# A change to a kernel

A Trainium2 kernel in Tile. Each change is traced through the code before it is run; then its result is given, and at the end why.

## The inputs

From the reference program:

~~~python
D_MODEL = 2048
BATCH = 1
SEQ = 256
DEPTH = 2
GRID_W = 64
CTX_LEN = 256
N_EVEN = (DEPTH + 1) // 2
N_ODD = DEPTH // 2
EPS = 1e-6
HY_WIDTH = D_MODEL // 2
HY_ORDER = 2
HY_SHORT = 3
HY_BANDS = 16
HY_EMB = 2 * HY_BANDS + 1
HY_FFN = 64
HY_TARGET = 1e-2
HY_FAST_PCT = 0.3
HY_SLOW_PCT = 1.5
S5_WIDTH = D_MODEL // 2
S5_GROUP = 16
S5_GROUPS = S5_WIDTH // S5_GROUP
S5_STATE = 64
S5_DT_MIN = 1e-3
S5_DT_MAX = 1e-1
EVEN_IN = (HY_ORDER + 2) * HY_WIDTH + 2 * S5_WIDTH
EVEN_MIX = HY_WIDTH + S5_WIDTH
DA_HEAD = 64
DA_HEADS = D_MODEL // (2 * DA_HEAD)
DA_QK = DA_HEADS * 2 * DA_HEAD
DA_V = DA_HEADS * 2 * DA_HEAD
ODD_IN = 2 * DA_QK + 2 * DA_V
Q_BLOCK = 128
ROPE_BASE = 10000.0
kernel_name = 'hybrid_hyena_s5_diffattn_dit'
~~~

The reference program's inputs, by name, type and shape:

~~~text
x: float32 [1, 256, 2048]
c: float32 [1, 2048]
ctx: float32 [1, 256, 2048]
c_ctx: float32 [2048]
mod_w: float32 [2, 2048, 6144]
mod_b: float32 [2, 6144]
norm_w: float32 [2, 2048]
ev_in_w: float32 [1, 2048, 6144]
ev_out_w: float32 [1, 2048, 2048]
hy_conv_w: float32 [1, 3, 3072]
hy_conv_b: float32 [1, 3072]
hy_w1: float32 [1, 33, 64]
hy_b1: float32 [1, 64]
hy_w2: float32 [1, 64, 64]
hy_b2: float32 [1, 64]
hy_w3: float32 [1, 64, 4096]
hy_b3: float32 [1, 4096]
hy_freq: float32 [1, 2, 64]
hy_skip: float32 [1, 2, 1024]
s5_a_re: float32 [1, 2, 64, 64]
s5_a_im: float32 [1, 2, 64, 64]
s5_log_dt: float32 [1, 2, 64]
s5_b_re: float32 [1, 2, 64, 64, 16]
s5_b_im: float32 [1, 2, 64, 64, 16]
s5_c_re: float32 [1, 2, 64, 16, 64]
s5_c_im: float32 [1, 2, 64, 16, 64]
s5_d: float32 [1, 1024]
s5_glu_w: float32 [1, 1024, 1024]
s5_glu_b: float32 [1, 1024]
od_in_w: float32 [1, 2048, 8192]
od_out_w: float32 [1, 2048, 2048]
da_q_norm: float32 [1, 64]
da_k_norm: float32 [1, 64]
da_lq1: float32 [1, 64]
da_lk1: float32 [1, 64]
da_lq2: float32 [1, 64]
da_lk2: float32 [1, 64]
da_subln: float32 [1, 128]
~~~

## The kernel

This version passes the check below. Parts that the changes do not touch are left out, as marked.

~~~python
import math
from contextlib import ExitStack, nullcontext
import numpy as np
import concourse.bass as bass
import concourse.tile as tile
from concourse import mybir
from concourse._compat import with_exitstack
F32 = mybir.dt.float32
F32R = mybir.dt.float32r
I32 = mybir.dt.int32
AF = mybir.ActivationFunctionType
ALU = mybir.AluOpType
MULT, ADD, SUB = ALU.mult, ALU.add, ALU.subtract
D = 2048
N = 256
EPS = 1e-6
LAM_INIT = 0.8 - 0.6 * math.exp(-0.3)
INV2PI = 0.15915494309189535
PI_A, PI_B, PI_C = 6.28125, 1.9350051879882812e-3, 3.0199159819567528e-7
LOG2E = 1.4426950408889634
LN2A, LN2B = 0.693359375, -2.12194440054690583e-4
MAGIC = 12582912.0
PI_LO = 3.1415925
def split12(x):
    x = np.asarray(x, np.float64)
    m, e = np.frexp(x)
    hi = np.ldexp(np.rint(m * 4096.0), e - 12)
    return np.stack([hi, x - hi], axis=1).astype(np.float32)
def constants():
# ... lines 30 to 51 left out
    for h, p in enumerate((pos // 64, pos % 64)):
        a = p.astype(np.float32)[:, None] * fr[None, :]
        for q in range(2):
            s = slice(h * 32 + q * 16, h * 32 + q * 16 + 16)
            cos[:, s] = np.cos(a)
            sin[:, s] = np.sin(a) * (1 if q else -1)
# ... lines 58 to 60 left out
    return {
        "pick": pick,
        "ident": np.eye(128, dtype=np.float32),
        "dft": np.ascontiguousarray(dft, np.float32),
        "idft": np.ascontiguousarray(idft, np.float32),
# ... lines 66 to 69 left out
class K:
    def __init__(self, tc, pool, psum):
        self.tc, self.nc, self.pools, self.psum, self.n = tc, tc.nc, [pool], psum, 0
    def t(self, shape, tag, dt=F32, bufs=1):
        self.n += 1
        return self.pools[-1].tile(list(shape), dt, name=f"{tag}_{self.n}", tag=tag, bufs=bufs)
    def m(self, shape, tag, dt=F32, bufs=1):
        self.n += 1
        return self.pools[0].tile(list(shape), dt, name=f"{tag}_{self.n}", tag=tag, bufs=bufs)
    def e(self, shape, tag, dt=F32, bufs=1):
        self.n += 1
        return self.pools[1].tile(list(shape), dt, name=f"{tag}_{self.n}", tag=tag, bufs=bufs)
    def bank(self, tag, shape=(128, 512)):
        self.n += 1
        return self.psum.tile(list(shape), F32, name=f"ps_{tag}_{self.n}", tag=tag,
                              bufs=2)
def mm3(nc, out, lhs, rhs, start, stop):
    (lh, ll), (rh, rl) = lhs, rhs
    nc.tensor.matmul(out, lh, rh, start=start, stop=False)
    nc.tensor.matmul(out, lh, rl, start=False, stop=False)
    nc.tensor.matmul(out, ll, rh, start=False, stop=stop)
def reduce_angle(k, x, shape, tag):
    v = k.nc.vector
    n = k.t(shape, tag + "_n")
    v.tensor_scalar(n, x, INV2PI, MAGIC, op0=MULT, op1=ADD)
    v.tensor_scalar(n, n, MAGIC, None, op0=SUB)
    for c in (PI_A, PI_B, PI_C):
        v.scalar_tensor_tensor(x, n, -c, x, op0=MULT, op1=ADD)
    v.tensor_scalar(x, x, PI_LO, -PI_LO, op0=ALU.min, op1=ALU.max)
def horner(v, o, x, cs):
    v.tensor_scalar(o, x, cs[-1], 1.0, op0=MULT, op1=ADD)
    for c in cs[-2::-1]:
        v.tensor_tensor(o, o, x, op=MULT)
        v.tensor_scalar(o, o, c, 1.0, op0=MULT, op1=ADD)
# ... lines 104 to 116 left out
def rsqrt(k, x, shape, tag):
    v = k.nc.vector
    y, t = k.t(shape, tag + "y", bufs=2), k.t(shape, tag + "t", bufs=2)
    k.nc.scalar.activation(t, x, AF.Sqrt)
    v.reciprocal(y, t)
    v.tensor_tensor(t, y, y, op=MULT)
    v.tensor_tensor(t, t, x, op=MULT)
    v.tensor_scalar(t, t, -0.5, 1.5, op0=MULT, op1=ADD)
    v.tensor_tensor(y, y, t, op=MULT)
    return y
def pair(k, src, shape, th, tl, bufs, pool=None):
    f = pool or k.t
    hi = f(shape, th, F32R, bufs)
    lo = f(shape, tl, F32R, bufs)
    k.nc.scalar.copy(hi, src)
    k.nc.vector.tensor_tensor(lo, src, hi.bitcast(F32), op=SUB)
    return hi, lo
def weights(k, src, shape, first=True):
    with k.tc.high_priority() if first else nullcontext():
        raw = k.m(shape, "raw", bufs=RAW)
        k.nc.sync.dma_start(raw, src)
        return pair(k, raw, shape, "whi", "wlo", SPL, k.m)
RAW, SPL = 3, 3
STEPS_E, STEPS_H, HF = 1, 1, 2
GW = 2
E0 = 4
CUTS = (16, 24, 32, 36, 37)
SU0 = 0
BLOCKS, AHEAD = (512, 512, 512, 512), 2
def s5_params(k, A, ident, P, LS, bscr, cscr):
    nc = k.nc
    v = nc.vector
    S = [128, 64]
# ... lines 150 to 157 left out
    for i in range(2):
        src = araw[:, i][:, None, :].to_broadcast([128, 2, 64])
        v.tensor_scalar(o[:, i].rearrange("q (u p) -> q u p", u=2), src, dt, None, op0=MULT)
        v.tensor_copy(o[:, 2 + i].rearrange("q (u p) -> q u p", u=2), src)
    b = k.bank("wk")
    for i in range(4):
        nc.tensor.transpose(b[:, i * 128:(i + 1) * 128], o[:, i], ident)
    PT = k.t([128, 4, 64], "s5pt")
    bv = b.rearrange("q (i a h c) -> q i a h c", i=4, a=16, h=2)
# ... lines 167 to 191 left out
    L = k.t([128, 2, 9, 64], "s5L")
# ... lines 193 to 215 left out
    def powers(o0, n, a):
        xr, xi = L[:, 0, 1:1 + n], L[:, 1, 1:1 + n]
        yr, yi = (L[:, r, a][:, None, :].to_broadcast([128, n, 64]) for r in range(2))
        zr, zi, w = L[:, 0, o0:o0 + n], L[:, 1, o0:o0 + n], u1[:, :n]
        v.tensor_tensor(zr, xr, yr, op=MULT)
        v.tensor_tensor(w, xi, yi, op=MULT)
        v.tensor_tensor(zr, zr, w, op=SUB)
        v.tensor_tensor(zi, xr, yi, op=MULT)
        v.tensor_tensor(w, xi, yr, op=MULT)
        v.tensor_tensor(zi, zi, w, op=ADD)
# ... lines 226 to 229 left out
    for n in range(9):
        v.tensor_copy(P[:, :, 0, :, 8 - n], Lg[:, :, n, 0])
        v.tensor_copy(P[:, :, 1, :, n], Lg[:, :, n, 1])
    v.tensor_copy(LS[:, 0], L[:, 0, 8][:, None, :].to_broadcast([128, 2, 64]))
    v.tensor_copy(LS[:, 1, 0], L[:, 1, 8])
    v.tensor_scalar(LS[:, 1, 1], L[:, 1, 8], -1.0, None, op0=MULT)
    for r, nm in enumerate(("s5_c_re", "s5_c_im")):
        CT = k.t([128, 16, 64], "s5C", bufs=2)
        Cn = k.t([128, 16, 2, 64], "s5n")
        nc.scalar.dma_start(Cn[:, :, 0], A[nm][0].rearrange("d (e g) c p -> (g c) (d e) p", e=8))
        nc.scalar.copy(Cn[:, :, 1], Cn[:, :, 0])
        for q4 in range(4):
            b = k.bank("wk")
            for j in range(4):
                nc.tensor.transpose(b[:, j * 128:(j + 1) * 128], Cn[:, q4 * 4 + j].rearrange("q u p -> q (u p)"), ident)
            bv = b.rearrange("q (j h c) -> q j h c", j=4, h=2)
            for h in range(2):
                e = nc.scalar.copy if (q4 + h) % 2 else v.tensor_copy
                e(CT[64 * h:64 * h + 64, q4 * 4:q4 * 4 + 4], bv[64 * h:64 * h + 64, :, h])
        nc.sync.dma_start(cscr[:, r * 1024:r * 1024 + 1024], CT.rearrange("p a c -> p (a c)"))
    BT = []
    for r, nm in enumerate(("s5_b_re", "s5_b_im")):
        BT.append(k.t([128, 64, 16], "s5C", bufs=2))
        Bn = k.t([128, 2, 1024], "s5n")
        nc.scalar.dma_start(Bn[:, 0], A[nm][0].rearrange("d g p c -> (d g) (p c)"))
        nc.scalar.copy(Bn[:, 1], Bn[:, 0])
        for c4 in range(4):
            b = k.bank("wk")
            for j in range(4):
                nc.tensor.transpose(b[:, j * 128:(j + 1) * 128],
                                    Bn.rearrange("q u (p c) -> q (u p) c", c=16)[:, :, c4 * 4 + j], ident)
            bv = b.rearrange("q (j a h c) -> q j a h c", j=4, a=16, h=2)
            for h in range(2):
                e = nc.scalar.copy if (c4 + h) % 2 else v.tensor_copy
                e(BT[r][64 * h:64 * h + 64, :, c4 * 4:c4 * 4 + 4].rearrange("q (a c) j -> q j a c", a=16),
                  bv[64 * h:64 * h + 64, :, :, h])
    w = k.t([128, 2, 64, 16], "s5n")
    frb, fib = (f[:, :, None].to_broadcast([128, 64, 16]) for f in (fr, fi))
    v.tensor_tensor(w[:, 0], BT[1], fib, op=MULT)
    v.tensor_tensor(w[:, 1], BT[0], fib, op=MULT)
    v.tensor_tensor(BT[0], BT[0], frb, op=MULT)
    v.tensor_tensor(BT[1], BT[1], frb, op=MULT)
    v.tensor_tensor(BT[0], BT[0], w[:, 0], op=SUB)
    v.tensor_tensor(BT[1], BT[1], w[:, 1], op=ADD)
    for r in range(2):
        nc.sync.dma_start(bscr[:, r * 1024:r * 1024 + 1024], BT[r].rearrange("p a c -> p (a c)"))
def s5_load(k, scr, ct, tag="s5b"):
    x = k.t([128, 2, 2, 4, 16], tag, bufs=2)
    k.nc.sync.dma_start(x.rearrange("p r d g c -> p (r d) (g c)"),
                        scr.rearrange("p (x e y) -> p x e y", x=4, e=8)[:, :, ct])
    return x
def s5_load_u(k, uscr, ct):
    U = k.t([128, 8, 64], "s5U", bufs=2)
    b = uscr[ct * 128:ct * 128 + 128]
    k.nc.sync.dma_start(U, bass.AP(tensor=b.tensor, offset=b.offset, ap=[[64, 128], [16 * 512, 8], [1, 64]]))
    return U
def cprod(k, zr, zi, xr, xi, yr, yi, shape, negate):
    v = k.nc.vector
    t = k.t(shape, "s5t", bufs=2)
    v.tensor_tensor(zr, xr, yr, op=MULT)
    v.tensor_tensor(t, xi, yi, op=MULT)
    v.tensor_tensor(zr, zr, t, op=SUB)
    t = k.t(shape, "s5t", bufs=2)
    v.tensor_tensor(zi, xr, yi, op=MULT)
    v.tensor_tensor(t, xi, yr, op=MULT)
    if negate:
        v.scalar_tensor_tensor(zi, zi, -1.0, t, op0=MULT, op1=SUB)
    else:
        v.tensor_tensor(zi, zi, t, op=ADD)
def s5_state_in(k, P, bscr, uscr, ct, hc, W, ident):
    nc = k.nc
    v = nc.vector
    g0 = ct * 4
    B, U = s5_load(k, bscr, ct), s5_load_u(k, uscr, ct)
    for d in range(2):
        H = k.t([128, 2, 4, 16, 8], "s5HG", bufs=4)
        s0 = 1 - d
        Pr, Pi = (P[:, r, d, g0:g0 + 4, s0:s0 + 8][:, :, None, :].to_broadcast([128, 4, 16, 8]) for r in range(2))
        Br, Bi = (B[:, r, d][:, :, :, None].to_broadcast([128, 4, 16, 8]) for r in range(2))
        cprod(k, H[:, 0], H[:, 1], Br, Bi, Pr, Pi, [128, 4, 16, 8], False)
        HT = k.t([128, 2, 4, 128], "s5T", bufs=2)
        for r in range(2):
            b = k.bank("tp")
            for j in range(4):
                nc.tensor.transpose(b[:, j * 128:(j + 1) * 128], H[:, r, j].rearrange("p a b -> p (a b)"), ident)
            (nc.vector.tensor_copy if r else nc.scalar.copy)(HT[:, r].rearrange("p a b -> p (a b)"), b)
        wb = k.bank("wk", [128, 2, 4, 64])
        for r in range(2):
            for j in range(4):
                for h in range(2):
                    nc.tensor.matmul(wb[64 * h:64 * h + 64, r, j], HT[:, r, j, 64 * h:64 * h + 64], U[:, h * 4 + j],
                                     start=True, stop=True)
        for r in range(2):
            Wv = W[:, :, d, r, hc * 4:hc * 4 + 4].rearrange("p m g -> p g m")
            if d == 0:
                nc.scalar.copy(Wv[:, :, 1:65], wb[:, r])
            else:
                v.tensor_copy(Wv[:, :, 0:64], wb[:, r])
def s5_scan(k, LS, W, half, eng):
    Lh = k.t([128, 2, 2, 2, 16], "s5Lh")
    for a in range(2):
        for d in range(2):
            eng.tensor_copy(Lh[:, a, d], LS[:, a, :, d * 32 + half * 16:d * 32 + half * 16 + 16])
    def at(sf, sb, twice=False):
        b = W[:, sf]
        dims = ([[0, 2]] if twice else []) + [[(sb - sf) * 64 + 32, 2], [1, 32]]
        return bass.AP(tensor=b.tensor, offset=b.offset, ap=[list(b.ap[0])] + dims)
    eng.memset(W[:, 0, 0], 0.0)
    eng.memset(W[:, 32, 1], 0.0)
    def step(cf, cb, nf, nb):
        t = k.t([128, 2, 2, 32], "s5st", bufs=2)
        eng.tensor_tensor(t, Lh.rearrange("p a d r g -> p a d (r g)"), at(cf, cb, True), op=MULT)
        eng.tensor_tensor(t[:, 0], t[:, 0], at(nf, nb), op=ADD)
        b = t[:, 1]
        swapped = bass.AP(tensor=b.tensor, offset=b.offset + 16, ap=[list(b.ap[0]), [32, 2], [-16, 2], [1, 16]])
        eng.tensor_tensor(at(nf, nb).rearrange("p d (r g) -> p d r g", r=2),
                          t[:, 0].rearrange("p d (r g) -> p d r g", r=2), swapped, op=ADD)
    for j in range(32):
        step(j, 32 - j, j + 1, 31 - j)
    eng.tensor_copy(W[:, 64, 1], W[:, 0, 1])
    for j in range(31):
        step(32 + j, 64 - j, 33 + j, 63 - j)
def s5_out(k, P, bscr, cscr, uscr, td, ct, hc, W, ident):
    nc = k.nc
    v = nc.vector
    g0 = ct * 4
    B, C, U = s5_load(k, bscr, ct), s5_load(k, cscr, ct, "s5c"), s5_load_u(k, uscr, ct)
    Gs = []
    kb = k.bank("wk", [128, 2, 128])
    for d in range(2):
        G = k.t([128, 2, 4, 9, 16], "s5HG", bufs=4)
        Pr, Pi = (P[:, r, d, g0:g0 + 4][:, :, :, None].to_broadcast([128, 4, 9, 16]) for r in range(2))
        Cr, Ci = (C[:, r, d][:, :, None, :].to_broadcast([128, 4, 9, 16]) for r in range(2))
        cprod(k, G[:, 0], G[:, 1], Cr, Ci, Pr, Pi, [128, 4, 9, 16], True)
        Gs.append(G)
        sl = slice(1 - d, 9 - d)
        Bd = k.t([128, 2, 4, 32], "s5Bd", bufs=1)
        nc.gpsimd.memset(Bd, 0.0)
        for h in range(2):
            v.tensor_copy(Bd[64 * h:64 * h + 64, :, :, 16 * h:16 * h + 16], B[64 * h:64 * h + 64, :, d])
        for r in range(2):
            for j in range(4):
                nc.tensor.matmul(kb[32 * j:32 * j + 32, d], Bd[:, r, j], G[:, r, j, sl], start=r == 0, stop=r == 1)
    ks = k.t([128, 15, 16], "s5ks", bufs=1)
    kv = kb.rearrange("q d (e c) -> q d e c", c=16)
    nc.scalar.copy(ks[:, 0:8], kv[:, 0])
    nc.scalar.copy(ks[:, 8:15], kv[:, 1, 1:8])
    v.tensor_tensor(ks[:, 7], ks[:, 7], kv[:, 1, 0], op=ADD)
    b = ks[:, 0]
    nc.sync.dma_start(td, bass.AP(tensor=b.tensor, offset=b.offset, ap=[list(b.ap[0]), [16, 8], [1, 128]]))
    T = k.t([128, 8, 128], "s5T", bufs=2)
    nc.sync.dma_start(T, bass.AP(tensor=td.tensor, offset=td.offset, ap=[[128, 128], [16 * 1024, 8], [1, 128]]))
    yb = k.bank("wk", [128, 4, 128])
    for j in range(4):
        for h in range(2):
            nc.tensor.matmul(yb[64 * h:64 * h + 64, j], U[:, h * 4 + j], T[:, j * 2 + h], start=True, stop=False)
        for d in range(2):
            for r in range(2):
                for h in range(2):
                    s = slice(64 * h, 64 * h + 64)
                    nc.tensor.matmul(yb[s, j], W[s, d:d + 64, d, r, hc * 4 + j], Gs[d][s, r, j, d:d + 8],
                                     start=False, stop=d == 1 and r == 1)
    ys = k.t([128, 8, 4, 16], "s5ys", bufs=1)
    nc.scalar.copy(ys, yb.rearrange("p j (r c) -> p r j c", c=16))
    ob = k.bank("tp", [128, 8, 64])
    for r in range(8):
        for h in range(2):
            s = slice(64 * h, 64 * h + 64)
            nc.tensor.matmul(ob[s, 7 - r], ys[s, r].rearrange("p a c -> p (a c)"), ident[s, s], start=True, stop=True)
    return ob
@with_exitstack
def hybrid_kernel(ctx: ExitStack, tc: tile.TileContext, A, out):
    nc = tc.nc
    v, act, pe, dma = nc.vector, nc.scalar, nc.tensor, nc.sync
    main = ctx.enter_context(tc.tile_pool(name="main", bufs=1))
    psum = ctx.enter_context(tc.tile_pool(name="psum", bufs=1, space=bass.MemoryType.PSUM))
    dram = ctx.enter_context(tc.tile_pool(name="dram", bufs=1, space=bass.MemoryType.DRAM))
    k = K(tc, main, psum)
    def phase(name):
        class Phase:
            def __enter__(s):
                s.p = tc.tile_pool(name=name, bufs=1)
                k.pools.append(s.p.__enter__())
            def __exit__(s, *a):
                k.pools.pop()
                return s.p.__exit__(*a)
        return Phase()
    uscr = dram.tile([1024, 8, 64], F32, name="uscr")
    bscr = dram.tile([128, 2048], F32, name="bscr")
    cscr = dram.tile([128, 2048], F32, name="cscr")
    kscr = dram.tile([2, 4, 128, 1024], F32, name="kscr")
    mscr = dram.tile([8, 128, 512], F32, name="mscr")
    x1scr = dram.tile([2, 4, 128, 512], F32, name="x1scr")
    gscr = dram.tile([8, 128, 512], F32, name="gscr")
    gates = dram.tile([2, 2, 2048], F32, name="gates")
    td = [dram.tile([128, 8, 128], F32, name=f"td{i}") for i in range(8)]
    ident = k.m([128, 128], "ident")
    act.dma_start(ident, A["ident"])
    pick = k.m([128, 2], "pick")
    act.dma_start(pick, A["pick"])
    ones = k.m([128, 1], "ones")
    v.memset(ones, 1.0)
    even = phase("even")
    even.__enter__()
    P = k.e([128, 2, 2, 32, 9], "s5P")
    LS = k.e([128, 2, 2, 64], "s5LS")
    invl1 = k.e([128, 2, 8], "invl1")
    def columns(name, rows):
        r = sum(n for _, n in rows)
        x = k.e([r, 128], "mrow")
        o = 0
        for src, n in rows:
            act.dma_start(x[o:o + n], src)
            o += n
        b = k.bank("tp")
        pe.transpose(b[:, :r], x, ident[:r, :r])
        c = k.m([128, r], name)
        v.tensor_copy(c, b[:, :r])
        return c
    def r128(ap):
        return ap.rearrange("(r p) -> r p", p=128)
    xa = [(A["ctx"][0], 0), (A["ctx"][0], 128), (A["x"][0], 0), (A["x"][0], 128)]
    def x_tiles():
        x = {}
        for n in range(4):
            for t, (src, r0) in enumerate(xa):
                x[t, n] = k.m([128, 512], "hlo", bufs=16)
                dma.dma_start(x[t, n], src[r0:r0 + 128, n * 512:n * 512 + 512])
        return x
    cc = columns("pk3", [(r128(A["c"][0]), 16), (r128(A["c_ctx"]), 16), (A["da_subln"], 1)])
    pk1 = columns("pk1", [(r128(A["mod_b"][0]), 48), (r128(A["mod_b"][1]), 48), (r128(A["norm_w"][0]), 16),
                          (r128(A["norm_w"][1]), 16)])
    cst = k.e([128, 16, 32], "cst")
    v.memset(cst, 0.0)
    for s in range(2):
        act.activation(cst[:, :, s], cc[:, 16 * s:16 * s + 16], AF.Silu)
    def modulation(layer, r, load, bank):
        b = k.bank(bank)
        for kk in range(16):
            w = load(A["mod_w"][layer][kk * 128:kk * 128 + 128, r * 2048:r * 2048 + 2048])
            for j in range(4):
                pe.matmul(b[32 * j:32 * j + 32], cst[:, kk], w(j), start=kk == 0, stop=kk == 15)
            yield
        m = k.e([128, 512], "mrow", bufs=1)
        if r == 2:
            gate_rows(layer, m, b)
            return
        act.copy(m, b)
        mods[layer, r] = (mod_scale if r else mod_columns)(layer, r, m)
    mods = {}
    def load_late(src):
        ts = []
        for j in range(2):
            w = k.e([128, 2, 512], "gw", bufs=GW)
            dma.dma_start(w, src[:, j * 1024:j * 1024 + 1024].rearrange("p (a b) -> p a b", a=2))
            ts.append(w)
        return lambda j: ts[j // 2][:, j % 2]
    def mod_columns(layer, r, m):
        b = k.bank("tp", [128, 4, 128])
        for q in range(4):
            pe.transpose(b[:, q], m[:, q * 128:q * 128 + 128], ident)
        o = k.m([128, 4, 4, 2], f"mod{layer}{r}", bufs=1)
        bias = pk1[:, layer * 48 + r * 16:layer * 48 + r * 16 + 16].rearrange("p (j q) -> p j q", j=4)
        v.tensor_tensor(o, b.rearrange("p q (j s) -> p j q s", j=4)[:, :, :, :2],
                        bias[:, :, :, None].to_broadcast([128, 4, 4, 2]), op=ADD)
        return o.rearrange("p j q s -> p (j q) s")
    def gate_rows(layer, g, b):
        v.memset(g, 0.0)
        bias = A["mod_b"][layer, 4096:6144].rearrange("(j c) -> j c", j=4)
        for s in range(2):
            dma.dma_start(g[s::32], bias)
        v.tensor_tensor(g, g, b, op=ADD)
        for s in range(2):
            dma.dma_start(gates[layer, s].rearrange("(j c) -> j c", j=4), g[s::32])
    def gate(layer, s, n, tag, bufs):
        g = k.t([128, 512], tag, bufs=bufs)
        r = gates[layer, s, n * 512:n * 512 + 512]
        dma.dma_start(g, bass.AP(tensor=r.tensor, offset=r.offset, ap=[[0, 128], [1, 512]]))
        return g
    def mod_scale(layer, r, m):
        sc = mod_columns(layer, r, m)
        nw = pk1[:, 96 + layer * 16:112 + layer * 16][:, :, None].to_broadcast([128, 16, 2])
        v.scalar_tensor_tensor(sc, sc, 1.0, nw, op0=ADD, op1=MULT)
        return sc
    def normalise(ssq, n):
        rs = k.m([128, n], f"rs{n}", bufs=2)
        v.tensor_reduce(rs, ssq, axis=mybir.AxisListType.X, op=ADD)
        v.tensor_scalar(rs, rs, 1.0 / D, EPS, op0=MULT, op1=ADD)
        return rsqrt(k, rs, [128, n], f"rsq{n}")
    def hidden_tile(xn, d, sc, sh, bufs):
        b = k.bank("tp")
        for t in range(4):
            pe.transpose(b[:, t * 128:t * 128 + 128], xn[t, d // 4][:, d % 4 * 128:d % 4 * 128 + 128], ident)
        hf = k.t([128, 512], "hf", bufs=bufs)
        hi = k.m([128, 512], "hhi", F32R, 16)
        lo = k.m([128, 512], "hlo", F32R, 16)
        v.tensor_scalar(hf[:, :256], b[:, :256], sc[:, 1:2], sh[:, 1:2], op0=MULT, op1=ADD)
        act.activation(hf[:, 256:], b[:, 256:], AF.Identity, scale=sc[:, 0:1], bias=sh[:, 0:1])
        act.copy(hi, hf)
        v.tensor_tensor(lo, hf, hi.bitcast(F32), op=SUB)
        return hi, lo
    def halves(src, f, tag):
        x = f([128, 2, 256], tag, F32R, 16)
        act.copy(x[:, 0], src)
        v.tensor_tensor(x[:, 1], src, x[:, 0].bitcast(F32), op=SUB)
        return x[:, 0], x[:, 1]
    def mixed(src):
        hi, lo = pair(k, src, [128, 512], "hhi", "hlo", 16, k.m)
        return [(hi[:, s * 256:s * 256 + 256], lo[:, s * 256:s * 256 + 256]) for s in range(2)]
    def hidden_half(xn, d, sc, sh, s):
        b = k.bank("tp")
        for t in range(2):
            pe.transpose(b[:, t * 128:t * 128 + 128], xn[2 * s + t, d // 4][:, d % 4 * 128:d % 4 * 128 + 128], ident)
        hf = k.t([128, 256], "hf", bufs=2)
        act.activation(hf, b[:, :256], AF.Identity, scale=sc[:, 1 - s:2 - s], bias=sh[:, 1 - s:2 - s])
        return halves(hf, k.e, "h1") if s else halves(hf, k.m, "hhi")
    def cols128(W, col, nk):
        def piece(o):
            return weights(k, W[o * 1024:o * 1024 + 1024, col:col + 128].rearrange("(a p) m -> p a m", p=128), [128, 8, 128])
        for o in range(nk // 8):
            hi, lo = piece(o)
            for a in range(8):
                yield o * 8 + a, hi[:, a], lo[:, a]
    def project(W, col, h, lo_tok=0, n_tok=512, steps=0):
        b = k.bank("acc")
        nk = len(h)
        for kk, hi, lo in cols128(W, col, nk):
            s = slice(lo_tok, lo_tok + n_tok)
            mm3(nc, b[:, :n_tok], (hi, lo), (h[kk][0][:, s], h[kk][1][:, s]), kk == 0, kk == nk - 1)
            if kk % (nk // 2) == 0:
                fill(steps)
        return b
    def rows(W, col, h, toks, bs, k0, k1):
        for o in range(k0, k1, 2):
            hi, lo = weights(k, W[o * 128:o * 128 + 256, col:col + 512].rearrange("(a p) m -> p a m", p=128), [128, 2, 512])
            for b, t in zip(bs, toks):
                for a in range(2):
                    s = slice(t % 2 * 128, t % 2 * 128 + 128)
                    hh, hl = h[o + a][t // 2]
                    mm3(nc, b, (hh[:, s], hl[:, s]), (hi[:, a], lo[:, a]), o + a == 0, o + a == len(h) - 1)
    def project_rows(W, col, h, toks, done):
        bs = [k.bank("acc" if i < 2 else "aux") for i in range(len(toks))]
        rows(W, col, h, toks, bs, 0, len(h))
        for b, t in zip(bs, toks):
            done(t, b)
    def run(g):
        for _ in g:
            pass
    def late():
        for layer, r in ((0, 2), (1, 0), (1, 1), (1, 2)):
            yield from modulation(layer, r, load_late, "aux")
    rest = late()
    due = [0]
    def fill(n):
        due[0] += n
        while due[0] >= 1:
            due[0] -= 1
            next(rest, None)
# ... lines 588 to 592 left out
    spill = {u: dram.tile([128, 512], F32, name=f"spill_{u[0]}{u[1]}") for u in units}
    def conv(m, b, pt):
        b = b.rearrange("p (s t) -> p s t", s=2)
        w0, w1, w2 = (pk2[:, a * 24 + m:a * 24 + m + 1] for a in range(3))
        act.activation(pt, b, AF.Identity, scale=w1, bias=pk2[:, 72 + m:73 + m])
        v.scalar_tensor_tensor(pt[:, :, 1:], b[:, :, :255], w0, pt[:, :, 1:], op0=MULT, op1=ADD)
        v.scalar_tensor_tensor(pt[:, :, :255], b[:, :, 1:], w2, pt[:, :, :255], op0=MULT, op1=ADD)
    def unit(kind, i, steps):
        b = project(W_in, {"sg": 5120, "hg": 3072, "hp": 0}[kind] + i * 128, h, steps=steps)
        with tc.high_priority():
            o = k.e([128, 512], "out", bufs=2)
            if kind == "hp":
                conv(i, b, o.rearrange("p (s t) -> p s t", s=2))
            else:
                act.activation(o, b, AF.Silu)
            dma.dma_start(spill[kind, i], o)
    with phase("start"):
        sm = k.t([64, 4], "hysm")
        for i, ap in enumerate((A["hy_b1"][0], A["hy_freq"][0][0], A["hy_b2"][0], A["hy_freq"][0][1])):
            act.dma_start(sm[:, i:i + 1], ap.rearrange("(p o) -> p o", o=1))
        ft = k.t([33, 256], "hyz")
        w1 = k.t([33, 64], "hyw1")
# ... lines 615 to 621 left out
        for i, w in enumerate((w1, w2)):
            b = k.bank("wk")
            pe.matmul(b[:64, :256], w, prev, start=True, stop=True)
            z = k.t([64, 256], "hyz")
            v.tensor_scalar(z, b[:64, :256], sm[:, 2 * i:2 * i + 1], sm[:, 2 * i + 1:2 * i + 2], op0=ADD, op1=MULT)
# ... lines 627 to 633 left out
        blocks, todo, tiles = [], [], {}
# ... lines 635 to 644 left out
        def ensure(mb):
            while todo and sum(w for _, w in tiles.values()) * 4 * 128 < mb * 1048576:
                c0, r, kk, n, w = todo.pop()
                two = n * w == 1024
                t = k.e([128, n, w], "gw", bufs=GW) if two else k.m([128, n, w], "hhi", bufs=16)
                src = A["mod_w"][0][kk * 128:kk * 128 + n * 128, r * 2048 + c0:r * 2048 + c0 + w]
                dma.dma_start(t, src.rearrange("(a p) m -> p a m", p=128))
                for i in range(n):
                    tiles[c0, r, kk + i] = t[:, i], w
# ... lines 654 to 664 left out
        def vectors(c0, w, r):
# ... lines 666 to 673 left out
            m = k.e([128, 512], "mrow", bufs=1)
            act.copy(m[:, :w], b[:, :w])
            nd = w // 128
            b = k.bank("tp", [128, 4, 2])
            for q in range(nd):
                pe.matmul(b[:, q], m[:, q * 128:q * 128 + 128], pick, start=True, stop=True)
            o = k.t([128, 4, 2], f"mc{r}", bufs=2)[:, :nd]
            bias = pk1[:, r * 16 + c0 // 128:r * 16 + c0 // 128 + nd]
            v.tensor_tensor(o, b[:, :nd], bias[:, :, None].to_broadcast([128, nd, 2]), op=ADD)
            return o
        def hidden_block(c0, w):
            d0, nd = c0 // 128, w // 128
            sc, sh = (vectors(c0, w, r) for r in (1, 0))
            nw = pk1[:, 96 + d0:96 + d0 + nd][:, :, None].to_broadcast([128, nd, 2])
            v.scalar_tensor_tensor(sc, sc, 1.0, nw, op0=ADD, op1=MULT)
            ensure((c0 + w) / 64 + AHEAD)
            for d in range(nd):
                h.append(hidden_tile(x, d0 + d, sc[:, d], sh[:, d], HF))
        def s5_inputs(c0, w, first, last):
            nd, nu = w // 128, 1024 // w
            for c in range(0, 8, nu):
                src = W_in[c0:c0 + w, 4096 + c * 128:4096 + (c + nu) * 128]
                hi, lo = weights(k, src.rearrange("(a p) m -> p a m", p=128), [128, nd, nu * 128], c0 > SU0)
                for z in range(nu):
                    ct = c + z
                    b = k.bank("acc")
                    for a in range(nd):
                        ms = slice(z * 128, z * 128 + 128)
                        mm3(nc, b, (hi[:, a, ms], lo[:, a, ms]), h[c0 // 128 + a], a == 0, a == nd - 1)
                    if first:
                        act.copy(su[ct], b)
                    elif not last:
                        v.tensor_tensor(su[ct], su[ct], b, op=ADD)
                    else:
                        u = k.t([128, 8, 64], "hf", bufs=HF)
                        v.tensor_tensor(u, su[ct].rearrange("p (c s) -> p s c", s=8), b.rearrange("p (c s) -> p s c", s=8), op=ADD)
                        dma.dma_start(uscr[ct * 128:ct * 128 + 128], u)
                    yield
        su_steps = iter(())
# ... lines 713 to 717 left out
        for q in range(4):
            dq = k.t([128, 2, 256], "decay")
            act.dma_start(dq, A["decay"][:, :, q * 256:q * 256 + 256].rearrange("e p c -> p e c"))
            for i in range(2):
                w3 = k.t([65, 2, 256], "hyw3", bufs=2)
                c0 = i * 2048 + q * 256
                w3a = A["hy_w3"][0].rearrange("f (i d c) -> f i d c", i=2, d=2)[:, i, :, q * 256:q * 256 + 256]
                act.dma_start(w3[:64], w3a)
                act.dma_start(w3[64:65], A["hy_b3"].rearrange("o (i d c) -> o i d c", i=2, d=2)[:, i, :, q * 256:q * 256 + 256])
                w3h, w3l = pair(k, w3, [65, 2, 256], "hyw3h", "hyw3l", 1)
                hf = k.t([128, 2, 2, 256], "s5C", bufs=2)
                for e in range(2):
                    b = k.bank("wk", [128, 2, 256])
                    es = slice(e * 128, e * 128 + 128)
                    mm3(nc, b, (h2h[:, es], h2l[:, es]), (w3h, w3l), True, True)
                    v.tensor_tensor(hf[:, e], b, dq[:, e][:, None, :].to_broadcast([128, 2, 256]), op=MULT)
                v.memset(hf[0:1, 0, 1], 0.0)
                s, d = (k.t([128, 2, 256], n, bufs=1) for n in ("hys", "hyd"))
                v.tensor_tensor(s, hf[:, :, 0], hf[:, :, 1], op=ADD)
                v.tensor_tensor(d, hf[:, :, 0], hf[:, :, 1], op=SUB)
                act.activation(hf, hf, AF.Abs)
                v.tensor_tensor(hf[:, 0], hf[:, 0], hf[:, 1], op=ADD)
                v.tensor_tensor(hf[:, 0, 0], hf[:, 0, 0], hf[:, 0, 1], op=ADD)
                l1 = k.bank("wk")
                for c in range(2):
                    pe.matmul(l1[:, c:c + 1], hf[:, 0, 0, c * 128:c * 128 + 128], ones, start=True, stop=True)
                v.reciprocal(invl1[:, i, q * 2:q * 2 + 2], l1[:, :2])
                Kt = k.t([128, 4, 256], "s5L", bufs=1)
                for part, src in enumerate((s, d)):
                    sh, sl = pair(k, src, [128, 2, 256], "hysh", "hysl", 2)
                    b = k.bank("wk", [128, 2, 256])
                    for z in range(2):
                        for e in range(2):
                            f = part * 2 + e if z == 0 or e == part else 4 + part
                            mm3(nc, b[:, z], (dft[:, f, 0], dft[:, f, 1]), (sh[:, e], sl[:, e]), e == 0, e == 1)
                    act.copy(Kt[:, 2 * part:2 * part + 2], b)
                dma.dma_start(kscr[i, q], Kt.rearrange("p f c -> p (f c)"))
        s5_params(k, A, ident, P, LS, bscr, cscr)
        pk2 = columns("pk2", [(A["hy_conv_w"][0].rearrange("j (r p) -> (j r) p", p=128), 72),
                              (r128(A["hy_conv_b"][0]), 24),
                              (A["hy_skip"][0].rearrange("i (r p) -> (i r) p", p=128), 16),
                              (r128(A["s5_d"][0]), 8), (r128(A["s5_glu_b"][0]), 8)])
    with phase("s5"):
        def s5_first(half):
            W = k.t([128, 65, 2, 2, 16], "s5W", bufs=2)
            for hc in range(4):
                s5_state_in(k, P, bscr, uscr, half * 4 + hc, hc, W, ident)
            return W
        def s5_second(half, W):
            s5_scan(k, LS, W, half, v)
            for hc in range(4):
                ct = half * 4 + hc
                ob = s5_out(k, P, bscr, cscr, uscr, td[ct], ct, hc, W, ident)
                y = k.t([128, 8, 64], "s5y", bufs=1)
                dma.dma_start(y, uscr[ct * 128:ct * 128 + 128])
                v.scalar_tensor_tensor(y, y, pk2[:, 112 + ct:113 + ct], ob, op0=MULT, op1=ADD)
                g = k.t([128, 512], "s5ys", bufs=1)
                act.activation(g.rearrange("p (c s) -> p s c", s=8), y, AF.Gelu_apprx_tanh)
                dma.dma_start(gscr[ct], g)
        Ws = [s5_first(half) for half in range(2)]
        for half in range(2):
            s5_second(half, Ws[half])
        for u in units[:CUTS[0]]:
            unit(*u, STEPS_E)
    with phase("hyena"):
        dft = k.t([128, 4, 2, 128], "dft", F32R)
        nc.gpsimd.dma_start(dft, A["dft"][:, :4])
        inv = k.t([128, 4, 2, 256], "idft", F32R)
        nc.gpsimd.dma_start(inv, A["idft"])
        for q in range(4):
            parts = {}
            for j in range(3):
                for c in range(2):
                    pt = k.t([128, 2, 256], "part", bufs=7)
                    dma.dma_start(pt.rearrange("p s t -> p (s t)"), spill["hp", j * 8 + q * 2 + c])
                    parts[j, c] = pt
            u = [parts[0, c] for c in range(2)]
            for i in range(2):
                Kt = k.t([128, 4, 256], "hyK", bufs=2)
                dma.dma_start(Kt.rearrange("p f c -> p (f c)"), kscr[i, q])
                ut = []
                for e in range(2):
                    b = k.bank("tp", [128, 2, 2, 128])
                    for s in range(2):
                        for c in range(2):
                            pe.transpose(b[:, s, c], u[c][:, s, e::2], ident)
                    ut.append(pair(k, b.rearrange("p s c m -> p (s c m)"), [128, 512], "uh", "ul", 2))
                U = k.t([128, 4, 2, 256], "hyU")
                for part in range(2):
                    bs = []
                    for e in range(2):
                        b = k.bank("wk")
                        mm3(nc, b, (dft[:, part * 2 + e, 0], dft[:, part * 2 + e, 1]), ut[e], True, True)
                        bs.append(b.rearrange("p (s c) -> p s c", s=2))
                    ev = k.t([128, 2, 256], "hyt", bufs=3)
                    act.copy(ev, bs[0])
                    v.tensor_tensor(U[:, 2 * part], ev, bs[1], op=ADD)
                    if part == 0:
                        v.tensor_tensor(U[:, 1], ev, bs[1], op=SUB)
                    else:
                        v.tensor_tensor(U[:, 3], bs[1], ev, op=SUB)
                ys = []
                for r in range(2):
                    for p in range(2):
                        Ka = Kt[:, p if r == 0 else 2 + p][:, None, :].to_broadcast([128, 2, 256])
                        Kb = Kt[:, 2 + p if r == 0 else p][:, None, :].to_broadcast([128, 2, 256])
                        y, t = k.t([128, 2, 256], "hyt", bufs=3), k.t([128, 2, 256], "hyt", bufs=3)
                        v.tensor_tensor(y, U[:, p], Ka, op=MULT)
                        v.tensor_tensor(t, U[:, 2 + p], Kb, op=MULT)
                        v.tensor_tensor(y, y, t, op=SUB if r == 0 else ADD)
                        ys.append(pair(k, y, [128, 2, 256], "yh", "yl", 4))
                nu = []
                for c in range(2):
                    ob = k.bank("wk", [128, 2, 256])
                    for s in range(2):
                        for f in range(4):
                            cs = slice(c * 128, c * 128 + 128)
                            mm3(nc, ob[:, s], (ys[f][0][:, s, cs], ys[f][1][:, s, cs]), (inv[:, f, 0], inv[:, f, 1]), f == 0, f == 3)
                    ct = q * 2 + c
                    sk = pk2[:, 96 + i * 8 + ct:97 + i * 8 + ct]
                    y = k.t([128, 2, 256], "hyy", bufs=4)
                    act.activation(y, u[c], AF.Copy, scale=sk)
                    v.scalar_tensor_tensor(y, ob, invl1[:, i, ct:ct + 1], y, op0=MULT, op1=ADD)
                    v.tensor_tensor(y, y, parts[i + 1, c], op=MULT)
                    nu.append(y)
# ... lines 843 to 853 left out
        for ct in range(8):
# ... lines 855 to 862 left out
        for ct in range(8):
# ... lines 864 to 866 left out
        for ct in range(8):
# ... lines 868 to 879 left out
    for i, nm in enumerate(("da_lq1", "da_lq2", "da_lk1", "da_lk2")):
        act.dma_start(lq[:, i], bass.AP(tensor=A[nm].tensor, offset=A[nm].offset, ap=[[0, 128], [1, 64]]))
    v.tensor_tensor(lq[:, 0:2], lq[:, 0:2], lq[:, 2:4], op=MULT)
    ls, le, nlam = k.e([128, 2], "ls"), k.e([128, 2], "le"), k.e([128, 1], "nlam")
# ... lines 884 to 890 left out
    for i, nm in enumerate(("da_q_norm", "da_k_norm")):
        act.dma_start(nw[:, i], bass.AP(tensor=A[nm].tensor, offset=A[nm].offset, ap=[[0, 128], [1, 64]]))
    v.tensor_scalar(nw[:, 0], nw[:, 0], 0.125, None, op0=MULT)
    rope = k.e([128, 2, 2, 64], "rope")
    act.dma_start(rope, A["rope"].rearrange("a t p j -> p a t j"))
    tab = k.e([128, 2, 2, 2, 64], "tab")
    for i in range(2):
        w = nw[:, i]
        v.tensor_tensor(tab[:, i, 0], rope[:, 0], w[:, None, :].to_broadcast([128, 2, 64]), op=MULT)
        for z in range(2):
            ws = w.rearrange("p (h z j) -> p h z j", h=2, z=2)[:, :, 1 - z][:, None].to_broadcast([128, 2, 2, 16])
            v.tensor_tensor(tab[:, i, 1].rearrange("p t (h z j) -> p t h z j", h=2, z=2)[:, :, :, z],
                            rope[:, 1].rearrange("p t (h z j) -> p t h z j", h=2, z=2)[:, :, :, z], ws, op=MULT)
    def heads(i, tl, b, dst, t0):
        with tc.high_priority():
# ... lines 906 to 911 left out
            x = k.e([128, 8, 64], "qx", bufs=2)
            v.tensor_tensor(x, b.rearrange("p (h j) -> p h j", h=8), r[:, :, None].to_broadcast([128, 8, 64]), op=MULT)
        y = k.e([128, 8, 64], "qy", bufs=2)
        if tl is None:
            v.tensor_tensor(y, x, nw[:, i][:, None, :].to_broadcast([128, 8, 64]), op=MULT)
        else:
            v.tensor_tensor(y, x, tab[:, i, 0, tl][:, None, :].to_broadcast([128, 8, 64]), op=MULT)
            z = sq.rearrange("p (h j) -> p h j", h=8)
            z4, x4 = (a.rearrange("p h (a z j) -> p (h a) z j", a=2, z=2) for a in (z, x))
            s4 = tab[:, i, 1, tl].rearrange("p (a z j) -> p a z j", a=2, z=2)
            for e in range(2):
                v.tensor_tensor(z.rearrange("p h (a z j) -> p h a z j", a=2, z=2)[:, :, :, e],
                                x.rearrange("p h (a z j) -> p h a z j", a=2, z=2)[:, :, :, 1 - e],
                                s4[:, :, e][:, None].to_broadcast([128, 8, 2, 16]), op=MULT)
            v.tensor_tensor(y, y, z, op=ADD)
        tb = k.bank("tp", [128, 4, 128])
        yf = y.rearrange("p h j -> p (h j)")
        for c in range(4):
            pe.transpose(tb[:, c], yf[:, c * 128:c * 128 + 128], ident)
        hi, lo = (x[:, :, t0:t0 + 128] for x in dst)
        act.copy(hi, tb)
        v.tensor_tensor(lo, tb, hi.bitcast(F32), op=SUB)
    with phase("mix"):
# ... lines 935 to 966 left out
    with phase("attention"):
        hl = [x[1] for x in h]
        om = []
        for c in range(4):
# ... lines 971 to 974 left out
            project_rows(W_in, 2048 + c * 512, h, range(4), lambda t, b: heads(1, None if t < 2 else t - 2, b, kT, t * 128))
            project_rows(W_in, 4096 + c * 512, h, range(4), lambda t, b: act.copy(vt[:, t], b))
            for hd in range(4):
                b = project(W_in, 6144 + (c * 4 + hd) * 128, hl, 0, 256)
# ... lines 979 to 981 left out
                for qt in range(2):
# ... lines 983 to 985 left out
                    for m in range(2):
                        s = slice(64 * m, 64 * m + 64)
                        b = k.bank("wk")
                        mm3(nc, b, [x[s, hd, qt * 128:qt * 128 + 128] for x in qT], [x[s, hd] for x in kT], True, True)
                        v.tensor_reduce(mx[:, m:m + 1], b, axis=mybir.AxisListType.X, op=ALU.max, negate=True)
                        p = k.t([128, 512], "prob", bufs=4)
                        act.activation(p, b, AF.Exp, bias=mx[:, m:m + 1], accum_out=z[:, m:m + 1])
# ... lines 993 to 996 left out
                    v.scalar_tensor_tensor(ps[0], ps[1], z[:, 1:2], ps[0], op0=MULT, op1=ADD)
                    tb = k.bank("tp", [128, 4, 128])
                    for t in range(4):
                        pe.transpose(tb[:, t], ps[0][:, t * 128:t * 128 + 128], ident)
                    act.copy(wT[:, :, qt * 128:qt * 128 + 128], tb)
                ob = k.bank("tp")
                for qt in range(2):
                    qs = slice(qt * 128, qt * 128 + 128)
                    b = k.bank("wk")
                    for t in range(4):
                        pe.matmul(b[:, :128], wT[:, t, qs], vt[:, t, hd * 128:hd * 128 + 128], start=t == 0, stop=t == 3)
# ... lines 1008 to 1012 left out
                    v.tensor_scalar(o2, b[:, :128], r, None, op0=MULT)
                    pe.transpose(ob[:, qs], o2, ident)
                o = k.t([128, 256], "og", bufs=2)
                v.scalar_tensor_tensor(o, ob[:, :256], sw, gt, op0=MULT, op1=MULT)
                om.append([None, halves(o, k.m, "hlo")])
        def residual(n, t, b):
            g, xt = gate(1, 0, n, "prob", 4), k.t([128, 512], "prob", bufs=4)
            dma.dma_start(xt, x1scr[t - 2, n])
            v.tensor_tensor(g, b, g, op=MULT)
            v.tensor_tensor(g, g, xt, op=ADD)
            dma.dma_start(out[0, t * 128 - 256:t * 128 - 128, n * 512:n * 512 + 512], g)
# ... lines 1024 to 1033 left out
_INS = ["x", "c", "ctx", "c_ctx", "mod_w", "mod_b", "norm_w", "ev_in_w", "ev_out_w", "hy_conv_w", "hy_conv_b",
# ... lines 1035 to 1037 left out
def build(nc, inputs):
    arrays, aps = {}, {}
    for name, a in list(inputs.items()) + list(constants().items()):
        a = np.ascontiguousarray(a)
        arrays[f"in_{name}_dram"] = a
        aps[name] = nc.dram_tensor(f"in_{name}_dram", a.shape, mybir.dt.from_np(a.dtype), kind="ExternalInput").ap()
    out = nc.dram_tensor("out_0_dram", (1, N, D), F32, kind="ExternalOutput").ap()
    with tile.TileContext(nc) as tc:
        hybrid_kernel(tc, aps, out)
    return arrays
def kernel(**inputs):
    import concourse.bacc as bacc
    from concourse.bass_utils import run_bass_kernel_spmd
    nc = bacc.Bacc("TRN2", target_bir_lowering=False, num_devices=1)
    arrays = build(nc, {n: inputs[n] for n in _INS})
    r = run_bass_kernel_spmd(nc, [arrays], core_ids=[0])
    return r.results[0]["out_0_dram"]
~~~

## The check

Each version is built for the chip and then run in the instruction-level simulator with its race detector on. The run must end, and the outputs must be finite and agree with the reference within bounds. A version can fail by a data race, a semaphore race, a deadlock, NaN or inf, wrong values, a read of memory that it has not written, or a refusal by the build. The simulator fills memory that was never written with NaN and refuses most reads of bytes that still belong to an earlier tile. Tile gives a tile its slot at its first write; tiles of one tag take their slots in the order in which the code first writes them, while other ready work may be reordered; a deadlock over slots is found when the kernel is built. The race detector takes semaphore waits and drains, with what follows from them, as order. Queue order serves between TensorE's matmuls and transposes, except in the row-tile case below; on another engine it does not order a compute instruction's write after an earlier compute instruction's read, whatever the distance. It also counts as data races, when nothing orders them, two engines on one PSUM bank and 32-partition quadrant, reads included; two matmuls from different row tiles of one tiling mode into one bank and quadrant; and two Pool instructions in which different Q7 cores both read or both write the same 16 partitions, the cores being counted from each operand's start partition. A wait on an engine's compute instruction covers its earlier compute instructions. Most reads of SBUF or PSUM bytes last written under another tensor's name are refused, padding included.

## Change 1, to the kernel above

~~~diff
--- before.py
+++ after.py
@@ -303,8 +303,7 @@
     B, U = s5_load(k, bscr, ct), s5_load_u(k, uscr, ct)
     for d in range(2):
         H = k.t([128, 2, 4, 16, 8], "s5HG", bufs=4)
-        s0 = 1 - d
-        Pr, Pi = (P[:, r, d, g0:g0 + 4, s0:s0 + 8][:, :, None, :].to_broadcast([128, 4, 16, 8]) for r in range(2))
+        Pr, Pi = (P[:, r, d, g0:g0 + 4, d:d + 8][:, :, None, :].to_broadcast([128, 4, 16, 8]) for r in range(2))
         Br, Bi = (B[:, r, d][:, :, :, None].to_broadcast([128, 4, 16, 8]) for r in range(2))
         cprod(k, H[:, 0], H[:, 1], Br, Bi, Pr, Pi, [128, 4, 16, 8], False)
         HT = k.t([128, 2, 4, 128], "s5T", bufs=2)
@@ -349,7 +348,7 @@
     eng.tensor_copy(W[:, 64, 1], W[:, 0, 1])
     for j in range(31):
         step(32 + j, 64 - j, 33 + j, 63 - j)
-def s5_out(k, P, bscr, cscr, uscr, td, ct, hc, W, ident):
+def s5_out(k, P, bscr, cscr, uscr, td, yscr, ct, hc, W, ident):
     nc = k.nc
     v = nc.vector
     g0 = ct * 4
@@ -357,46 +356,46 @@
     Gs = []
     kb = k.bank("wk", [128, 2, 128])
     for d in range(2):
-        G = k.t([128, 2, 4, 9, 16], "s5HG", bufs=4)
-        Pr, Pi = (P[:, r, d, g0:g0 + 4][:, :, :, None].to_broadcast([128, 4, 9, 16]) for r in range(2))
-        Cr, Ci = (C[:, r, d][:, :, None, :].to_broadcast([128, 4, 9, 16]) for r in range(2))
-        cprod(k, G[:, 0], G[:, 1], Cr, Ci, Pr, Pi, [128, 4, 9, 16], True)
+        G = k.t([128, 2, 4, 16, 8], "s5HG", bufs=4)
+        Pr, Pi = (P[:, r, d, g0:g0 + 4, 1 - d:9 - d][:, :, None, :].to_broadcast([128, 4, 16, 8]) for r in range(2))
+        Cr, Ci = (C[:, r, d][:, :, :, None].to_broadcast([128, 4, 16, 8]) for r in range(2))
+        cprod(k, G[:, 0], G[:, 1], Cr, Ci, Pr, Pi, [128, 4, 16, 8], True)
         Gs.append(G)
-        sl = slice(1 - d, 9 - d)
         Bd = k.t([128, 2, 4, 32], "s5Bd", bufs=1)
         nc.gpsimd.memset(Bd, 0.0)
         for h in range(2):
             v.tensor_copy(Bd[64 * h:64 * h + 64, :, :, 16 * h:16 * h + 16], B[64 * h:64 * h + 64, :, d])
         for r in range(2):
             for j in range(4):
-                nc.tensor.matmul(kb[32 * j:32 * j + 32, d], Bd[:, r, j], G[:, r, j, sl], start=r == 0, stop=r == 1)
+                nc.tensor.matmul(kb[32 * j:32 * j + 32, d], Bd[:, r, j], G[:, r, j], start=r == 0, stop=r == 1)
     ks = k.t([128, 15, 16], "s5ks", bufs=1)
-    kv = kb.rearrange("q d (e c) -> q d e c", c=16)
+    kv = kb.rearrange("q d (c e) -> q d e c", c=16)
     nc.scalar.copy(ks[:, 0:8], kv[:, 0])
     nc.scalar.copy(ks[:, 8:15], kv[:, 1, 1:8])
     v.tensor_tensor(ks[:, 7], ks[:, 7], kv[:, 1, 0], op=ADD)
     b = ks[:, 0]
     nc.sync.dma_start(td, bass.AP(tensor=b.tensor, offset=b.offset, ap=[list(b.ap[0]), [16, 8], [1, 128]]))
+    To = k.t([128, 8, 128], "s5T", bufs=2)
+    nc.sync.dma_start(To, bass.AP(tensor=td.tensor, offset=td.offset, ap=[[128, 128], [16 * 1024, 8], [1, 128]]))
     T = k.t([128, 8, 128], "s5T", bufs=2)
-    nc.sync.dma_start(T, bass.AP(tensor=td.tensor, offset=td.offset, ap=[[128, 128], [16 * 1024, 8], [1, 128]]))
-    yb = k.bank("wk", [128, 4, 128])
-    for j in range(4):
-        for h in range(2):
-            nc.tensor.matmul(yb[64 * h:64 * h + 64, j], U[:, h * 4 + j], T[:, j * 2 + h], start=True, stop=False)
-        for d in range(2):
-            for r in range(2):
-                for h in range(2):
-                    s = slice(64 * h, 64 * h + 64)
-                    nc.tensor.matmul(yb[s, j], W[s, d:d + 64, d, r, hc * 4 + j], Gs[d][s, r, j, d:d + 8],
+    nc.scalar.copy(T.rearrange("q g (c e) -> q g e c", c=16), To.rearrange("q g (e c) -> q g e c", c=16))
+    yb = k.bank("wk", [128, 8, 64])
+    for h in range(2):
+        s = slice(64 * h, 64 * h + 64)
+        for j in range(4):
+            g = h * 4 + j
+            nc.tensor.matmul(yb[:, g], T[:, j * 2 + h], U[:, g], start=True, stop=False)
+            for d in range(2):
+                for r in range(2):
+                    nc.tensor.matmul(yb[:, g], Gs[d][s, r, j].rearrange("q c e -> q (c e)"), W[s, d:d + 64, d, r, hc * 4 + j],
                                      start=False, stop=d == 1 and r == 1)
-    ys = k.t([128, 8, 4, 16], "s5ys", bufs=1)
-    nc.scalar.copy(ys, yb.rearrange("p j (r c) -> p r j c", c=16))
-    ob = k.bank("tp", [128, 8, 64])
-    for r in range(8):
-        for h in range(2):
-            s = slice(64 * h, 64 * h + 64)
-            nc.tensor.matmul(ob[s, 7 - r], ys[s, r].rearrange("p a c -> p (a c)"), ident[s, s], start=True, stop=True)
-    return ob
+    ys = k.t([128, 8, 64], "s5ys", bufs=1)
+    nc.scalar.copy(ys, yb)
+    nc.sync.dma_start(bass.AP(tensor=yscr.tensor, offset=yscr.offset, ap=[[64, 128], [16 * 512, 8], [1, 64]]), ys)
+    yt = k.t([128, 8, 64], "s5yt", bufs=1)
+    nc.sync.dma_start(yt, yscr)
+    b = yt[:, 7]
+    return bass.AP(tensor=b.tensor, offset=b.offset, ap=[list(b.ap[0]), [-64, 8], [1, 64]])
 @with_exitstack
 def hybrid_kernel(ctx: ExitStack, tc: tile.TileContext, A, out):
     nc = tc.nc
@@ -422,6 +421,7 @@
     x1scr = dram.tile([2, 4, 128, 512], F32, name="x1scr")
     gscr = dram.tile([8, 128, 512], F32, name="gscr")
     gates = dram.tile([2, 2, 2048], F32, name="gates")
+    yscr = [dram.tile([128, 8, 64], F32, name=f"yscr{i}") for i in range(8)]
     td = [dram.tile([128, 8, 128], F32, name=f"td{i}") for i in range(8)]
     ident = k.m([128, 128], "ident")
     act.dma_start(ident, A["ident"])
@@ -767,7 +767,7 @@
             s5_scan(k, LS, W, half, v)
             for hc in range(4):
                 ct = half * 4 + hc
-                ob = s5_out(k, P, bscr, cscr, uscr, td[ct], ct, hc, W, ident)
+                ob = s5_out(k, P, bscr, cscr, uscr, td[ct], yscr[ct], ct, hc, W, ident)
                 y = k.t([128, 8, 64], "s5y", bufs=1)
                 dma.dma_start(y, uscr[ct * 128:ct * 128 + 128])
                 v.scalar_tensor_tensor(y, y, pk2[:, 112 + ct:113 + ct], ob, op0=MULT, op1=ADD)
~~~

### Trace

**Step 1. The hunks in order.**
- `s5_state_in`: the window on `P`'s last axis goes from `s0:s0 + 8` (`s0 = 1 - d`) to `d:d + 8`. It feeds `H` (tag `s5HG`), then `W`.
- `s5_out` gains `yscr`.
- `G` becomes `[128, 2, 4, 16, 8]` with window `1 - d:9 - d`. The `kb` matmuls read all of `G[:, r, j]`, and `kv` splits as `(c e)`.
- New `To` (tag `s5T`, bufs 2) takes the `td` reload. ScalarE permutes it into `T`.
- `yb` becomes `[128, 8, 64]`, one `wk` bank. Operands swap: `T` and `Gs` are stationary, `U` and `W` are moving. `h` is now the outer loop.
- `ys` is `[128, 8, 64]` and goes out to `yscr` and back into `yt` (new tag `s5yt`). A reversed view is returned. The `tp` bank `ob` is gone.
- Eight DRAM tiles `yscr`; the call passes `yscr[ct]`.

**Step 2. What `P` holds.** `P[:, :, 0, :, 8 - n]` and `P[:, :, 1, :, n]` take `Lg[:, :, n, d]`. The lines that build `Lg` are left out. Taking entry n as power n, index i holds power 8−i for d=0 and power i for d=1.

**Step 3. The state-input window.**
- Old d=0: indices 1..8, powers 7..0. Token s of a chunk gets power 7−s, which fits a forward step of power 8 per chunk (`LS` from `L[:, 0, 8]`).
- Old d=1: indices 0..7, powers 0..7.
- New d=0: indices 0..7, powers 8..1. New d=1: indices 1..8, powers 1..8.

Every state input, and so all of `W`, gains one factor of λ. Both slices stay inside size 9. Does `s5_out` remove the factor?

**Step 4. The state output.** The old matmul read `Gs[d][s, r, j, d:d + 8]`, which is powers 8..1 for d=0 and 1..8 for d=1. The new `G` uses `1 - d:9 - d`, which is powers 7..0 for d=0 and 0..7 for d=1. At each e that is one power lower. The product of `G` and `W` keeps its total power, so the shift cancels. The negated imaginary part from `cprod(..., True)` is unchanged.

**Step 5. `kb` and `ks`.** The old `sl = slice(1 - d, 9 - d)` equals the new window, so the values match. Columns are now c·8+e, and `"q d (c e) -> q d e c", c=16` restores the (e, c) view. `ks` and `td` are therefore as before. The start flags per quadrant `32 * j` are untouched: r=0 starts all four quadrants and r=1 accumulates. The d=1 start clears bits only after d=0's group has closed.

**Step 6. `To`, `T` and slots.** `To` is written whole by the same DMA pattern. The copy gives `T[q, g, c*8 + e] = To[q, g, e*16 + c]`, all 1024 elements per partition. Could two slots deadlock? Tag `s5T` writes in the order: 16 `HT`, then `To0, T0, To1, T1, …`. `T0` needs `To0` live, which takes two slots. `To1` waits for `To0`'s release after the copy. `T1` waits for `T0`'s release after ct=0's matmuls, which need nothing from ct=1. No cycle forms.

On `s5HG` (bufs 4) two `G` are live per call. On `wk` (bufs 2), `kb` is released after the `ks` reads, before `yb` completes. Space: `G` shrinks from 4608 to 4096 bytes across four slots, −2048, and `yt` adds 2048. The phase total does not grow.

**Step 7. Values in `yb`.** `matmul(yb[:, g], T[:, j * 2 + h], U[:, g])` has K=128, M=128 and N=64, and gives partition c·8+e and column chunk. It is the transpose of the old product, with the same pairing `j * 2 + h` against `h * 4 + j`. The `Gs`/`W` matmul has K=64 and M=128, with both operands starting at partition `64 * h`. `W[s, d:d + 64, d, r, …]` is a strided moving operand of 64 columns, step 64 elements, inside the partition's row.

Does a later `start=True` spoil an earlier group? The Trainium skill, "PSUM — Partial Sum Buffer", states that a first matmul clears the written-bits of the whole bank on its quadrants, not the data. Group g finishes its five matmuls before g+1 starts, and the columns are disjoint. The sums survive.

**Step 8. The way back.** `ys[p, g, n]` lands at offset p·64 + g·8192 + n? The pattern is `[[64, 128], [16 * 512, 8], [1, 64]]`, so the group step is 16·512 = 8192 elements. `yscr[ct]` is `[128, 8, 64]`, which is 65536 elements. The largest offset is 127·64 + 7·8192 + 63 = 65535, in bounds, and every element is named once. With p = c·8+e the offset is (g·16 + c)·512 + e·64 + n, so `yt[g*16 + c, e, n]` is fully written under its own name.

The old `ob` held partition h·64 + j·16 + c at index `7 - r`. Since g = h·4+j the partitions are the same. The view from `yt[:, 7]` with step −64 maps index i to e = 7−i, spanning offsets 448 down to 0. Layout agrees. In `scalar_tensor_tensor`, `y` and the view are both SBUF and both start at partition 0.

**Step 9. Row tiles in the `yb` bank.** Every new matmul writes `yb[:, g]`: all 128 partitions, all four quadrants, one bank. The TensorE sequence for ct=0:
- g=0..3 (h=0): one K=128 matmul, then four K=64 matmuls with operands at partitions 0..63, row tile 0, 128 columns.
- g=4..7 (h=1): one K=128 matmul, then four K=64 matmuls with operands at partitions 64..127, row tile 64, 128 columns.

The Trainium skill, "TensorE: Matmul & The Clock Gate", ties the row position to the operands' start partition. So the matmuls of g=3 and g=4 come from different row tiles of the same 64-row, 128-column mode, and they write the same bank and quadrants.

In the old code the output was `yb[s, j]`, so row tile 0 wrote quadrants 0–1 and row tile 64 wrote quadrants 2–3. That separation is gone.

What orders them? All eight groups share one tile, `k.bank("wk", [128, 8, 64])`, and Tile gives two TensorE instructions queue order only. The check does not accept queue order across row tiles, and different columns of one bank do not help. The K=128 matmul for g=4 lies between them, but it is neither a semaphore wait nor a drain. Its inputs `T` and `U` were already waited on for g=0. No reader touches `yb` until `nc.scalar.copy(ys, yb)` after g=7, so no printed line makes TensorE wait on its own g≤3 matmuls. The suspicion stays open and leads to a bank conflict.

**Step 10. Weighing.** Powers, layouts, bounds, slots and space close in steps 3–8, so the build should succeed and the arithmetic should match. The remaining fault is step 9. It arises in the first `s5_out` call at g=4, d=0, r=0, against the row-tile-0 matmuls of g=0..3, and it follows from program structure on every schedule. A lesser chance remains that the intervening full-height matmul counts as order, in which case the version passes. The forecast is a data race on the `yb` bank.

Verdict before the run: it fails with a data race (chance of passing: 17 in 100).

### Result

The version failed with a data race.

~~~text
PsumBankConflict: PSUM bank conflict (core 0): PE WRITE(ps_wk_753_3377) and the earlier PE WRITE(ps_wk_753_3377) both use PSUM bank 2, partitions 0-31, and nothing orders them: the earlier instruction is PE instruction #2321 and engine PE is only synchronized with PE instructions through #2282. PSUM collision: two Tensor Engine matmuls from different row tiles (stationary operands at SBUF partitions 0 and 64, tiling mode 64x128) write the same PSUM bank quadrant (partitions 0-127 and 0-127) without ordering. The PE array runs different row tiles of one tiling mode concurrently; on trn2 this is NRT error 1004 (PSUM_COLLISION) at 4 or more fp32 columns per matmul and silently wrong sums at 1-2 columns.
Prior Instruction I-3397 :  PE Matmult out=[dt.float32@ps_wk_753_3377_set+192:[[512, 128], [1, 64]]] in=[dt.float32@s5W_544_2369_set+115:[[4160, 64], [64, 64]], dt.float32@s5HG_746_3347_set+896:[[1024, 64], [1, 128]]] start_tensor_calc=False stop_tensor_calc=True tile_size=(64, 128) tile_position=(0, 0) 
Current Instruction I-3399 :  PE Matmult out=[dt.float32@ps_wk_753_3377_set+256:[[512, 128], [1, 64]]] in=[dt.float32@s5W_544_2369_set+266240:[[4160, 64], [64, 64]], dt.float32@s5HG_742_3326_set+65536:[[1024, 64], [1, 128]]] start_tensor_calc=False stop_tensor_calc=False tile_size=(64, 128) tile_position=(64, 0) 
~~~

## Trying a fix

Step 9 found this: prior I-3397 is g=3 (`out` +192, row 0), current I-3399 is g=4 (+256, row 64), both in `ps_wk_753_3377`. A repair needs one bank per row tile; `wk` suffices, its slot waits ordering reuse.

~~~diff
--- before.py
+++ after.py
@@ -380,16 +380,16 @@
     T = k.t([128, 8, 128], "s5T", bufs=2)
     nc.scalar.copy(T.rearrange("q g (c e) -> q g e c", c=16), To.rearrange("q g (e c) -> q g e c", c=16))
-    yb = k.bank("wk", [128, 8, 64])
+    ys = k.t([128, 8, 64], "s5ys", bufs=1)
     for h in range(2):
+        yb = k.bank("wk", [128, 4, 64])
         s = slice(64 * h, 64 * h + 64)
         for j in range(4):
             g = h * 4 + j
-            nc.tensor.matmul(yb[:, g], T[:, j * 2 + h], U[:, g], start=True, stop=False)
+            nc.tensor.matmul(yb[:, j], T[:, j * 2 + h], U[:, g], start=True, stop=False)
             for d in range(2):
                 for r in range(2):
-                    nc.tensor.matmul(yb[:, g], Gs[d][s, r, j].rearrange("q c e -> q (c e)"), W[s, d:d + 64, d, r, hc * 4 + j],
+                    nc.tensor.matmul(yb[:, j], Gs[d][s, r, j].rearrange("q c e -> q (c e)"), W[s, d:d + 64, d, r, hc * 4 + j],
                                      start=False, stop=d == 1 and r == 1)
-    ys = k.t([128, 8, 64], "s5ys", bufs=1)
-    nc.scalar.copy(ys, yb)
+        nc.scalar.copy(ys[:, h * 4:h * 4 + 4], yb)
     nc.sync.dma_start(bass.AP(tensor=yscr.tensor, offset=yscr.offset, ap=[[64, 128], [16 * 512, 8], [1, 64]]), ys)
     yt = k.t([128, 8, 64], "s5yt", bufs=1)
~~~

Each `yb` now holds one row tile. The two can be live together in the two `wk` slots, after `kb` is released by its `ks` readers, which `T` needs anyway. Reuse of a bank waits for the ScalarE copy, which needs no later `wk` tile, so no slot cycle appears; `wk` keeps its two slots, so PSUM space stays the same. The two copies fill all of `ys`. What the race may have hidden is the `yscr` round trip and the reversed view, which the trace found sound. Chance of passing: 88 in 100.

The patched version passed the check.

The run confirms that the `yb` conflict is gone and that the `yscr` round trip and reversed view pass in the simulator; the patched version was not run on a chip. The patch cures the fault and keeps the whole change. It costs a second ScalarE copy per call, and `yb` now takes both `wk` slots in turn. "A repair needs one bank per row tile" is too strong: a wait between the two halves would also serve.

## Why change 1 failed

The deciding rule stands in the message and in the Trainium skill, "PSUM — Partial Sum Buffer": different row tiles of one tiling mode may not write one bank and quadrant together, and software must synchronise them. The earlier kernel wrote `yb[s, j]`, so the two row tiles used different quadrants.

A chip would be harmed where the two overlap: at 64 columns, message and skill page both give error 1004 (not run).

The trace in hindsight. Steps 9 and 10 decided it, and both hold: the conflict came in the bank and at the matmul they named.

The result settles the doubt of step 10: the full-height matmul between g=3 and g=4 gives no order that the check counts. What it does to the overlap on a chip was not run. The patched version keeps the windows, `To`/`T`, the `yscr` pattern and the reversed view, and its pass bears them out together in the simulator; none was tested alone. Steps 2–4 rested on the left-out lines that build `Lg`, as step 2 says. The trace named no second fault, and the runs showed none.

To carry over. When a change swaps a matmul's operands so that outputs once split by partition half now span all 128 partitions, list each matmul's operand start partition against its PSUM tile. Matmuls from different row tiles of one tiling mode must not write the same bank and quadrant without a wait or a drain that orders them; giving each row tile its own PSUM tile is the plain way to keep them apart.
